# A change to a kernel

A Trainium2 kernel in raw Bass. Each change is traced through the code before it is run; then its result is given, and at the end why.

## The inputs

From the reference program:

~~~python
D_MODEL = 2048
BATCH = 1
SEQ = 256
DEPTH = 1
D_MIX = D_MODEL
D_RNN = D_MIX // 2
RNN_BLOCKS = 16
RNN_BLOCK = D_RNN // RNN_BLOCKS
CONV_WIDTH = 4
LRU_C = 8.0
MLA_HEADS = 8
QK_NOPE = 128
QK_ROPE = 64
V_HEAD = 128
D_ATT = MLA_HEADS * V_HEAD
Q_LORA = 512
KV_LORA = 512
ROPE_THETA = 10000.0
Q_BLOCK = 128
EPS = 1e-6
IN_SPLITS = (D_RNN, D_RNN, Q_LORA, KV_LORA, QK_ROPE, D_ATT)
D_IN = D_RNN + D_RNN + Q_LORA + KV_LORA + QK_ROPE + D_ATT
ADA_SCALE = 0.5
DEPTH_2 = 2
CHUNK = 64
N_A_LAYERS = DEPTH_2 // 2
N_B_LAYERS = DEPTH_2 - N_A_LAYERS
HEAD_DIM = 128
A_HEADS = D_MODEL // (2 * HEAD_DIM)
A_QK_WIDTH = A_HEADS * 2 * HEAD_DIM
A_V_WIDTH = A_HEADS * 2 * HEAD_DIM
B_HEADS = D_MODEL // HEAD_DIM
B_WIDTH = B_HEADS * HEAD_DIM
ROT_DIM = HEAD_DIM // 4
ROPE_THETA_2 = 500000.0
D_FF = 256 * ((8 * D_MODEL // 3 + 255) // 256)
CONV_WIDTH_2 = 3
_drawn_inputs = setup_inputs
def setup_inputs(seed=0):
    out = dict(first_inputs(seed))
    for name, value in second_inputs(seed + 1).items():
        if name != "x":
            out[name + "_2"] = value
    return out
def setup_inputs(seed=0):
    import zlib
    import numpy as np
    out = dict(_drawn_inputs(seed))
    spreads = {}
    factors = {'conv_b': 4.911,
     'b_rg_a': 25.26,
     'b_rg_x': 8.0,
     'q_a_norm': 8.0,
     'kv_a_norm': 8.0,
     'q_norm_nope': 8.0,
     'q_norm_rope': 8.0,
     'k_norm_nope': 8.0,
     'k_norm_rope': 8.0,
     'ffn_norm_g_2': 3.305,
     'a_q_norm_g_2': 3.837,
     'a_k_norm_g_2': 4.109,
     'a_lambda_k2_2': 44.482,
     'a_subln_g_2': 3.412,
     'kv_norm_g_2': 16.426,
     'ffn_conv_b_2': 8.0}
    for name, (base, spread) in spreads.items():
        noise = np.random.default_rng([zlib.crc32(name.encode()), seed]).standard_normal(out[name].shape)
        drawn = base * np.exp(spread * noise) if base else spread * noise
        out[name] = __import__('jax').numpy.asarray(drawn.astype(out[name].dtype))
    for name, factor in factors.items():
        out[name] = (out[name] * factor).astype(out[name].dtype)
    return out
~~~

## The kernel

This version passes the check below. Parts that the changes do not touch are left out, as marked.

~~~python
from contextlib import ExitStack, contextmanager
import numpy as np
import concourse.bass as bass
from concourse import mybir
F32 = mybir.dt.float32
F32R = mybir.dt.float32r
BF16 = mybir.dt.bfloat16
I32 = mybir.dt.int32
ALU = mybir.AluOpType
ACT = mybir.ActivationFunctionType
AX_X = mybir.AxisListType.X
LN_EXP = "natural_log_exp_and_others"
P = 128
TOK = 256
# ... lines 15 to 42 left out
UK = 4
RING = 4
ADA_PARTS = [(0, 2), (2, 2), (4, 2), (6, 2), (8, 4), (12, 2), (14, 2)]
# ... lines 46 to 60 left out
ONE_RING, ONE_SPACE = 8, RING * UK * 512
ONE_SPAN, _at = [], 0
for _n in range(ONE_UNITS):
    _lora = _n < XR_AT and not any(q <= _n < q + 8 for q in QUARTER_AT)
    _size = LORA_COLS if _lora else UK * 256
    if _n == ONE_UNITS - 8:
        _at = ONE_SPACE // 2
    if _at + _size > ONE_SPACE:
# ... lines 69 to 84 left out
VEC = {}
# ... lines 86 to 118 left out
        self.sem, self.n, self.turn, self.per = sem, 0, None, 0
# ... lines 120 to 137 left out
class Tallies:
    def __init__(self, sems):
# ... lines 140 to 149 left out
        self.raw_in, self.unit_split = slots[:RING], slots[RING:]
# ... lines 151 to 161 left out
    def turns(self, eng, count, **per):
        names = SEMAPHORES + [f"{name}{s}" for name in ("raw_in", "unit_split") for s in range(RING)]
        with eng.Fori(0, count) as i:
            start = [t.n for t in self.all]
            for t, name in zip(self.all, names):
                t.turn, t.per = i, per.get(name, 0)
            yield i
            moved = {name: t.n - n for name, t, n in zip(names, self.all, start) if t.n != n}
            assert moved == {k: v for k, v in per.items() if v}, f"a turn moves {moved}"
            for t, n in zip(self.all, start):
                t.n, t.turn = n + t.per * count, None
def splits(units):
    return {f"unit_split{s}": units // RING for s in range(RING)}
FIRST_SEMAPHORES = (
    ["zeroed", "ada_used", "mod_ready", "mod_read", "xm_ready", "half_out", "half_added", "lora_read", "w1_used",
     "one_turned_ready", "one_turned_read", "one_sums_ready", "one_sums_read", "one_sq_ready", "one_rs_ready",
     "one_scores_ready", "one_scores_read", "one_mixed_ready", "one_mixed_read", "one_heads_out", "rgw_zeroed", "pack_in",
     "ada_product"]
    + [f"ada_in{s}" for s in range(ADA_RING)] + [f"w1_in{s}" for s in range(ONE_RING)]
    + [f"bank_read{b}" for b in range(4)] + [f"gate_in{s}" for s in range(RING)])
class FirstBlock:
    def __init__(self, sems):
        (self.zeroed, self.ada_used, self.mod_ready, self.mod_read, self.xm_ready, self.half_out, self.half_added, self.lora_read, self.w1_used,
         self.turned_ready, self.turned_read, self.sums_ready, self.sums_read, self.sq_ready, self.rs_ready,
         self.scores_ready, self.scores_read, self.mixed_ready, self.mixed_read, self.heads_out, self.rgw_zeroed,
         self.pack_in, self.ada_product, *slots) = [Tally(s) for s in sems]
        self.ada_in, slots = slots[:ADA_RING], slots[ADA_RING:]
        self.w1_in, slots = slots[:ONE_RING], slots[ONE_RING:]
        self.bank_read, self.gate_in = slots[:4], slots[4:]
def ada_on_tensor(n):
    return n % KT >= ADA_SHARED.get(n // KT, KT)
def ada_taken(n):
    mine = ada_on_tensor(n)
    return sum(1 for m in range(n + 1) if ada_on_tensor(m) == mine)
N_VECTORS = len(VEC_ROWS) - 1 + 2 + 3 + 1
FIRST_PACK = 6
# ... lines 198 to 204 stand in the diff
        at = VEC[name]
        if name in ("q_norm_rope", "k_norm_rope"):
            for e in range(2):
                yield at // P, (at % P, 1, e * ROPE), t[name]
            continue
        src = t[name]
        if name == "conv_w":
            src = src.rearrange("l j (f p) -> (l j f) p", p=P)
        elif len(src.shape) == 1:
            src = src.rearrange("(f p) -> f p", p=P)
        else:
            src = src.rearrange("l (f p) -> (l f) p", p=P)
        yield at // P, (at % P, rows, 0), src
    for first, src in ((VEC_CONV_W, t["ffn_conv_w_2"].rearrange("l j (f p) -> (l j f) p", p=P)),
                       (VEC_CONV_B, t["ffn_conv_b_2"].rearrange("l (f p) -> (l f) p", p=P))):
        done, rows = 0, src.shape[0]
        while done < rows:
            n = min(rows - done, P - (first + done) % P)
            yield (first + done) // P, ((first + done) % P, n, 0), src[done:done + n, :]
            done += n
def program(nc, t, out, consts):
    ctx = ExitStack()
    with ctx:
        sems = [ctx.enter_context(nc.semaphore(n)) for n in SEMAPHORES]
        sems += [ctx.enter_context(nc.semaphore(f"{name}{s}")) for name in ("raw_in", "unit_split") for s in range(RING)]
        first_sems = [ctx.enter_context(nc.semaphore(n)) for n in FIRST_SEMAPHORES]
        def flat(tile):
            return tile.rearrange("p a b -> p (a b)")
        def sb(name, shape, dt=F32):
            return ctx.enter_context(nc.sbuf_tensor(name, [P, *shape], dt))
        def begin_at(name, step):
            skip = (step - nc.sbuf_base) % 256
            if skip:
                sb(name, [skip // 4])
# ... lines 239 to 246 stand in the diff
        epsc, tiny = sb("epsc", [1]), sb("tiny", [1])
        identb = sb("identb", [P], BF16)
        causalb = sb("causalb", [P], BF16)
        chunkb = sb("chunkb", [P], BF16)
        vcol = sb("vcol", [PACKS * P])
        mod = sb("mod", [48])
        cosA, sinA = sb("cosA", [TOK]), sb("sinA", [TOK])
        sp8 = sb("sp8", [3, 8])
        small = sb("small", [48])
        S = [sb(f"S{e}", [2, TOK]) for e in range(2)]
        positions = S[0].bitcast(I32)
        LR = nc.alloc_sbuf_tensor_at("LR", [P, 2, 2, 3 * P], F32R, offset=nc.sbuf_base - 4 * TOK * 4)
        sq = [sb(f"sq{e}", [2, TOK]) for e in range(2)]
        rs = sb("rs", [2, TOK])
# ... lines 261 to 270 stand in the diff
        half = nc.alloc_sbuf_tensor_at("half", [P, KT, TOK], F32, offset=xs_at + KT * TOK * 4)
        gate_sum = nc.alloc_sbuf_tensor_at("gate_sum", [P, GATE_COLS], F32, offset=xs_at + KT * TOK * 4)
        ys = nc.alloc_sbuf_tensor_at("ys", [P, GROUP, 2 * TOK], F32R, offset=base)
        class Overlay:
            def __init__(self, prefix, start):
                self.prefix, self.at = prefix, start
            def __call__(self, name, shape, dt=F32):
# ... lines 278 to 286 stand in the diff
        xc = nc.alloc_sbuf_tensor_at("xc", [P, 4, 2, TOK], F32, offset=base + 8 * TOK * 4)
        ri = nc.alloc_sbuf_tensor_at("ri", [P, 4, 2, 2 * TOK], F32, offset=base + 16 * TOK * 4)
        o = Overlay("pro_", tail)
        xrow = o("xrow", [2, D])
        ada = o("ada", [2 * D])
        packs = o("packs", [PACKS, P])
        o = Overlay("one_", tail)
        rgw = o("rgw", [2, 8, P])
        p1 = [o(f"p{e}", [3 * P]) for e in range(2)]
        pT1 = [o(f"pT{e}", [3 * P]) for e in range(2)]
        qn, kn = o("qn", [8, TOK]), o("kn", [8, TOK])
        v1 = o("v", [2, HEADS * V_DIM])
        qpe = o("qpe", [4, TOK])
        ssq = sb("ssq", [2, TOK])
        rx, rxT = sb("rx", [TOK]), sb("rxT", [2])
        kpe = sb("kpe", [TOK])
        cos1, sin1 = sb("cos1", [TOK]), sb("sin1", [TOK])
        xrp = sb("xrp", [2, 3 + TOK])
        ones_r = sb("ones_r", [P], F32R)
        tri_r = sb("tri_r", [P], F32R)
        o = Overlay("two_", tail)
        qA, kA, vA = o("q", [2, TOK]), o("k", [2, TOK]), o("v", [2, TOK])
        pA, wA, wTA = o("p", [2, 3 * P]), o("w", [3 * P]), o("wT", [3 * P])
        oA = o("o", [2, TOK])
        qturn, kturn = o("qturn", [2, TOK]), o("kturn", [2, TOK])
        o = Overlay("three_", tail)
        LB = [o(f"L{e}", [3 * P]) for e in range(2)]
# ... lines 314 to 320 stand in the diff
        ob = [o(f"ob{e}", [2, TOK]) for e in range(2)]
        acc = [ctx.enter_context(nc.psum_tensor(f"acc{b}", [P, 2, 512], F32)) for b in range(2)]
        sums = ctx.enter_context(nc.psum_tensor("sums", [P, 512], F32))
# ... lines 324 to 329 stand in the diff
        def bank(b):
            return acc[b // 2][:, b % 2, :]
        def unit_tiles(n):
            return w1[:, ONE_SPAN[n][0]:ONE_SPAN[n][0] + UK * 256].rearrange("p (k n) -> p k n", k=UK)
        def lora_rows(n):
            return w1[:, ONE_SPAN[n][0]:ONE_SPAN[n][0] + LORA_COLS]
        def col(name, k=0):
            at = VEC[name] + k
            return vcol[:, at:at + 1]
        def both(tile):
            return tile[:, :].unsqueeze(1).to_broadcast([P, 2, TOK])
        def two(bank):
            return bank[:, :].rearrange("p (a b) -> p a b", a=2)
        block = ctx.enter_context(nc.Block())
        @block.sync
        def _(sp):
            T = Tallies(sems)
            F = FirstBlock(first_sems)
            unit = [FIRST_SLOT]
            def load(*pieces):
                s = unit[0] % RING
                if unit[0] < RING + FIRST_SLOT:
                    sp.wait_ge(T.gate_used.sem, GATE_LOADS - RING + s + 1)
                else:
                    sp.wait_ge(*T.unit_split[s].next())
                unit[0] += 1
                for to, src in pieces:
                    sp.dma_start(to(raw[:, s, :]), src).then_inc(T.raw_in[s].sem, UNIT // len(pieces))
            def tiles(w, row, cols, rows=UK):
                return w[row:row + rows * P, cols].rearrange("(k p) n -> p k n", p=P)
            def whole(slot):
                return slot.rearrange("p (k n) -> p k n", k=UK)
            def pair(w, cols, blocks=KT, row=0):
                for k in range(0, blocks, UK):
                    n = min(UK, blocks - k)
                    load((lambda slot, n=n: slot[:, 0:n * 256].rearrange("p (k n) -> p k n", k=n),
                          tiles(w, row + k * P, cols, n)))
# ... lines 367 to 371 left out
            def ada_load(part, r):
                n = ada_loads[0]
                ada_loads[0] += 1
                k0, kn = ADA_PARTS[part]
# ... lines 376 to 378 left out
                sp.dma_start(aring[:, n % ADA_RING, 0:2 * kn * P].rearrange("p (s c) -> p s c", s=2),
                             w_ada[r * P:(r + 1) * P, 0:2 * D].rearrange("p (s c) -> p s c", s=2)[:, :, k0 * P:(k0 + kn) * P])\
# ... lines 381 to 392 left out
            def pair_load(col0, u):
                one_load((unit_tiles, tiles(w_in, u * UK * P, slice(col0, col0 + 256))))
            def quarter_load(i, u):
                pair_load((XR + 256 * i) if i < 4 else (GR + 256 * (i - 4)), u)
            def gate_load():
                n = gate_loads[0]
                gate_loads[0] += 1
                if n >= RING:
                    sp.wait_ge(T.gate_used.sem, n - RING + 1)
                r, c = n % KT, 2 * D + (n // KT) * GATE_COLS
                sp.dma_start(raw[:, n % RING, :], w_ada[r * P:(r + 1) * P, c:c + GATE_COLS])\
                  .then_inc(F.gate_in[n % RING].sem, 16)
# ... lines 405 to 439 left out
            for m, name in enumerate(("w_rg_a", "w_rg_x")):
                for b in range(2):
                    r = slice(64 * b, 64 * b + 64)
# ... lines 443 to 463 left out
            def output_product(w, row=0, blocks=KT):
                per = 2 * -(-blocks // UK)
                with T.turns(sp, 4, **splits(per)) as i:
                    for e in range(2):
                        pair(w, bass.ds(i * 512 + e * 256, 256), blocks, row)
            def woven_product(w):
                for rows in (range(0, KT - UK, UK), range(KT - UK, KT, UK)):
                    for e in range(2):
                        for k in rows:
                            load((whole, tiles(w, k * P, slice(e * 256, e * 256 + 256))))
# ... lines 474 to 477 left out
            for n in range(8):
                cols = slice(n * 256, (n + 1) * 256)
                pair(w_out, cols)
# ... lines 481 to 492 left out
                for e in range(2):
                    for part in range(3):
                        pair(qkv, bass.ds(i * 512 + (part * D + e * 256), 256))
            woven_product(t["a_w_o_2"][0])
            ffn(0)
            for w, at in ((t["b_w_kv_2"], 0), (t["b_w_kv_2"], D), (t["b_w_q_2"][0], 0)):
                with T.turns(sp, B_HEADS // 4, **splits(8)) as i:
                    for e in range(2):
                        pair(w, bass.ds(i * 512 + (at + e * 256), 256))
            woven_product(t["b_w_o_2"][0])
            ffn(1)
        @block.gpsimd
        def _(pool):
            F = FirstBlock(first_sems)
            for k0, kn in ADA_PARTS:
                pool.memset(ada[:, 2 * P * k0:2 * P * (k0 + kn)], 0.0).then_inc(F.zeroed.sem, 1)
            pool.wait_ge(F.turned_ready.sem, 1 + KT // 4 + 1)
            pool.memset(rgw[:, :, :, :], 0.0).then_inc(F.rgw_zeroed.sem, 1)
        @block.tensor
        def _(pe):
            T = Tallies(sems)
            F = FirstBlock(first_sems)
            units, pairs = [FIRST_SLOT], [0]
            def next_acc():
                a = acc[pairs[0] % 2]
                if pairs[0] >= 2:
                    pe.wait_ge(*T.acc_read.next())
                else:
                    take(2 * pairs[0], 2 * pairs[0] + 1)
                pairs[0] += 1
                return a
            def unit_product(a, right, k0, blocks, before=None, tokens_out=False):
                s = units[0] % RING
                units[0] += 1
                pe.wait_ge(*T.unit_split[s].next())
# ... lines 528 to 543 stand in the diff
            def pair(right, blocks=KT, before=None, after=None, acc_wait=True, tokens_out=False):
                a = next_acc()
                for n, k0 in enumerate(range(0, blocks, UK)):
                    unit_product(a, right, k0, blocks, before, tokens_out)
                    if after:
                        after(n)
            def feature_sums(src, weights, out, first=True, last=True):
                for e in range(2):
                    mm = pe.matmul(out, weights, src[:, e, :], start=first and e == 0, stop=last and e == 1)
                return mm
            pe.wait_ge(*T.const_in.next(16))
            pe.wait_ge(T.c_in.sem, 16)
            pe.transpose(turned[:, 0:KT], packs[0:KT, 0, :], cst[0:KT, 0:KT]).then_inc(F.turned_ready.sem, 1)
            pe.wait_ge(F.zeroed.sem, len(ADA_PARTS))
            for b in range(4):
                pe.matmul(bank(b), ident, ada[:, 2 * D - 512:2 * D], start=True, stop=False)
            pe.wait_ge(*T.x_in.next(16))
            pe.wait_ge(T.dve_step.sem, 1)
            for g in range(KT // 2 + 1):
                if g < KT // 2:
                    out, ready, read = ((turned, F.turned_ready, F.turned_read), (scores, F.scores_ready, F.scores_read))[g % 2]
                    if g != 1:
                        pe.wait_ge(*read.next())
                    for e in range(2):
                        for m in range(2):
                            at = 256 * e + P * m
                            mm = pe.transpose(out[:, at:at + P], xrow[:, m, (2 * g + e) * P:(2 * g + e + 1) * P], ident)
                    mm.then_inc(ready.sem, 1)
                if g:
                    pe.wait_ge(*F.sq_ready.next())
                    feature_sums(sq[(g - 1) % 2], ones[:, :], sums[:, 0:TOK], g == 1, g == KT // 2)\
                        .then_inc(F.sums_ready.sem, 1)
            def turn_packs(first, last):
                pe.wait_ge(*F.turned_read.next())
                for n, k in enumerate(range(first, last)):
# ... lines 579 to 590 left out
            def mod_columns(part):
                pe.wait_ge(F.ada_used.sem, ada_taken(KT * part + ADA_SHARED.get(part, KT) - 1))
                pe.wait_ge(F.mod_read.sem, part)
                k0, kn = ADA_PARTS[part]
# ... lines 595 to 597 left out
                for n in range(2 * kn):
                    c, at = KT * (n // kn) + k0 + n % kn, (2 * k0 + n) * P
                    if part in ADA_SHARED:
                        mm = pe.matmul((scores, sums)[part][:, n * P:n * P + WIDE], ada[:, at:at + P], ones[:, 0:WIDE],
                                       start=False, stop=n == 2 * kn - 1)
                    else:
                        mm = pe.matmul(mixed[:, c:c + 1], ada[:, at:at + P], ones[:, 0:1], start=True, stop=True)
# ... lines 605 to 626 left out
            def two_tiles(out, right, k0, tokens_out=False, after=None):
                w = unit_tiles(one_unit())
                for j in range(2):
                    for k in range(UK):
                        x = right[:, k0 + k, :]
# ... lines 632 to 711 left out
            def latent_scores(hd):
                pe.wait_ge(*F.scores_read.next())
                r = ROPE * (hd % 2)
                for m in range(2):
                    q, w = slice(m * P, m * P + P), P * (m + 1)
                    at = m * P
                    pe.matmul(scores[:, at:at + w], qn[:, hd, q], kn[:, hd, 0:w], start=True, stop=False)
                    pe.matmul(scores[:, at:at + w], qpe[r:r + ROPE, hd // 2, q], kpe[r:r + ROPE, 0:w], start=False, stop=False)
                    mm = pe.matmul(scores[:, at + w - P:at + w], identb[:, :], causalb[:, :], start=False, stop=True)
# ... lines 721 to 727 left out
            def weigh(e, value, wT):
                at = e * TOK
                pe.matmul(mixed[:, at:at + TOK], value(0), wT[:, 0:TOK], start=True, stop=False)
                return pe.matmul(mixed[:, at + P:at + TOK], value(1), wT[:, TOK:TOK + P], start=False, stop=True)
# ... lines 732 to 774 left out
            def attention(slot):
                at = slot - 2
                if at % 2 == 0 and 0 <= at < 16:
                    latent_scores(at // 2)
                if at % 2 == 0 and 2 <= at < 18:
                    latent_turn(at // 2 - 1)
                if at >= 5 and (at - 5) % 4 == 0:
                    latent_out((at - 5) // 4)
# ... lines 783 to 838 left out
            def woven_product(meanwhile):
                T.lo_out.n += KT // 2
                ready, right = T.lo_out.n, lambda k: ys[:, k, :]
# ... lines 842 to 846 left out
                for k0 in range(0, KT - UK, UK):
                    unit_product(one, right, k0, KT)
                    meanwhile(0, k0 + UK)
                other = next_acc()
                for k0 in range(0, KT - UK, UK):
                    unit_product(other, right, k0, KT, before=lambda k: meanwhile(1, k))
                unit_product(one, right, KT - UK, KT, before=gated)
                unit_product(other, right, KT - UK, KT)
                with T.turns(pe, 3, acc_read=2, **splits(2 * KT // UK)):
                    for e in range(2):
                        pair(right)
            def residual_product(blocks=KT, stored=False, tiles=2, gates=None, meanwhile=None):
                T.lo_out.n += blocks // tiles
                ready = T.lo_out.n
                out = gates or {0: 2 // tiles, blocks - 2: 0}
                def gated(k):
                    if meanwhile and k >= blocks - 3:
# ... lines 864 to 866 left out
                def turn_out(e):
                    pe.wait_ge(*T.res_ready.next())
                    pe.wait_ge(*T.turned_read.next())
                    for j in range(2):
                        for m in range(2):
                            at = m * TOK + j * P
                            mm = pe.transpose(turned[:, at:at + P], fin[e][:, j, m * P:m * P + P], ident)
                    mm.then_inc(T.turned_ready.sem, 1)
                def two_pairs(first):
                    for e in range(2):
# ... lines 877 to 881 left out
                        pair(lambda k: ys[:, k, :], blocks, before=gated if first and e == 0 else None, after=after)
                per = dict(acc_read=2, **splits(2 * -(-blocks // UK)))
# ... lines 884 to 894 left out
            def diff_scores(c):
# ... lines 896 to 898 left out
                for m in range(2):
                    at, w = m * P, P * (m + 1)
                    pe.matmul(scores[:, at:at + w], qA[:, c, m * P:m * P + P], kA[:, c, 0:w], start=True, stop=False)
                    mm = pe.matmul(scores[:, at + w - P:at + w], identb[:, :], chunkb[:, :], start=False, stop=True)
# ... lines 903 to 955 left out
            def ffn(last):
# ... lines 957 to 961 left out
                for g in range(2):
# ... lines 963 to 968 left out
                    residual_product(GROUP, stored=g == 1 and last, tiles=1)
# ... lines 970 to 1011 left out
                        if n == 0 and not first:
                            stick_out()
                        if n == 0 and not (first and e == 0):
                            stick_scores()
                        if n == 3 and not (first and e == 0):
                            stick_sums(1)
                    def at_tile(k):
                        if k == 3 * UK + 1:
                            stick_sums(0)
                    pair(lambda k: xs[:, k, :], before=normed if first and e == 0 else at_tile, after=after)
            two_query_pairs(True)
            with T.turns(pe, B_HEADS // 4 - 1, **splits(8), acc_read=2, scores_read=2, turned_read=2,
                         weights_ready=4, mixed_read=6, probs_out=4):
                two_query_pairs(False)
            def last_heads(e, k):
                if (e, k) in ((0, UK), (1, 8)):
                    stick_out()
                if (e, k) == (0, UK):
                    stick_scores()
                if (e, k) in ((0, 3 * UK), (1, 4)):
                    stick_sums(e)
            woven_product(last_heads)
            ffn(True)
        @block.scalar
        def _(act):
            T = Tallies(sems)
            F = FirstBlock(first_sems)
            hi_count = [FIRST_SLOT]
            f = nc.scalar.activation
            def hi(n=1):
                for _ in range(n):
                    s = hi_count[0] % RING
                    act.wait_ge(*T.raw_in[s].next(UNIT))
                    if hi_count[0] >= RING + FIRST_SLOT:
                        act.wait_ge(*T.unit_used.next())
# ... lines 1047 to 1053 stand in the diff
                f(to[0], to[1], ACT.Copy).then_inc(T.hi_out.sem, 1)
            def root(width, n, to=None):
                act.wait_ge(*T.sums_ready.next())
                r = flat(rs[:, :, :])[:, 0:width] if to is None else to
                f(r, sums[:, 0:width], ACT.Ln, scale=1.0 / n, bias=epsc[:, 0:1]).then_inc(*T.sums_read.one())
                act.wait_ge(T.sums_read.sem, T.sums_read.now())
                f(r, r, ACT.Exp, scale=-0.5).then_inc(T.rs_ready.sem, 1)
            norms = [0]
            def norm_splits(n):
                for _ in range(n):
                    g = norms[0] % (KT // 2)
                    norms[0] += 1
                    split((xs[:, 2 * g:2 * g + 2, 0:TOK], tmp[g % 2][:, :, :]))
            act.preload_act_table(ACT.Silu)
            act.wait_ge(*F.turned_ready.next())
            f(small[:, 8:24], turned[:, 0:KT], ACT.Silu).then_inc(*F.turned_read.one())
            def vector_load(pack, part, src, landed):
                act.dma_start(packs[part[0]:part[0] + part[1], pack, part[2]:part[2] + src.shape[1]], src)\
                   .then_inc(landed.sem, 16)
            vectors = list(vector_loads(t))
            for v in vectors[:FIRST_PACK]:
                vector_load(*v, F.pack_in)
            act.preload_act_table_set(LN_EXP)
            for g in range(KT // 2):
                here, ready, read = ((turned, F.turned_ready, F.turned_read), (scores, F.scores_ready, F.scores_read))[g % 2]
                act.wait_ge(*ready.next())
                if g >= 2:
                    act.wait_ge(*F.sums_ready.next())
                f(flat(sq[g % 2][:, :, :]), here[:, :], ACT.Square).then_inc(F.sq_ready.sem, 1)
                f(flat(h[:, 2 * g:2 * g + 2, :]), here[:, :], ACT.Copy).then_inc(*read.one())
            def root_of(bank_sums, n, to, read, ready):
                f(to, bank_sums, ACT.Ln, scale=1.0 / n, bias=epsc[:, 0:1]).then_inc(*read.one())
                act.wait_ge(read.sem, read.now())
                f(to, to, ACT.Exp, scale=-0.5).then_inc(ready.sem, 1)
            act.wait_ge(*F.sums_ready.next(2))
            root_of(sums[:, 0:TOK], D, rs[:, 0, :], F.sums_read, F.rs_ready)
            def columns(first, last):
                act.wait_ge(*F.turned_ready.next())
                for n, k in enumerate(range(first, last)):
                    r = PACK_ROWS[k]
                    w = f(vcol[:, k * P:k * P + r], turned[:, n * P:n * P + r], ACT.Copy)
# ... lines 1095 to 1104 left out
            for i in range(8):
                act.wait_ge(F.w1_used.sem, QUARTER_AT[0] + i + 1)
                f(flat(half[:, 2 * i:2 * i + 2, :]), (turned, sums)[i % 2][:, :], ACT.Copy).then_inc(F.half_out.sem, 1)
# ... lines 1108 to 1140 left out
            for n, (what, g) in enumerate(U_PAIRS):
# ... lines 1142 to 1150 left out
                else:
                    f(v1[:, :, 256 * g:256 * g + 256], bank(U_BANK[n]).rearrange("p (m c) -> p m c", m=2), ACT.Copy)\
# ... lines 1153 to 1178 left out
            def latent_turned(hd):
                act.wait_ge(*F.turned_ready.next())
                f(pT1[hd % 2][:, :], turned[:, 0:3 * P], ACT.Copy).then_inc(*F.turned_read.one())
            def att_split(it):
                act.wait_ge(F.mixed_read.sem, 4 + it)
                f(ys[:, 8 + 2 * it:10 + 2 * it, 0:TOK], tmp[0][:, :, :], ACT.Copy).then_inc(T.hi_out.sem, 1)
# ... lines 1185 to 1225 left out
            def turned_to(to, width=3 * P):
                act.wait_ge(*T.turned_ready.next())
                f(to, turned[:, 0:width], ACT.Copy).then_inc(*T.turned_read.one())
            def residual_product(units=8, squares=True, stored=False, ahead=0, table=True, woven=False):
                def store(e, at, before):
# ... lines 1231 to 1233 left out
                    act.dma_start(out[0].rearrange("(m p) n -> p m n", p=P)[:, :, at], ob[e][:, :, :])\
                       .then_inc((T.store0, T.store1)[e].sem, 16)
                def two_pairs(first, i=None):
                    for e in range(2):
                        hi(2 if first and woven else units // 2 - (ahead if first and e == 0 else 0))
                        if squares:
                            act.wait_ge(*T.res_ready.next())
                            tiles = slice(2 * e, 2 * e + 2) if first else bass.ds(i * 4 + (4 + 2 * e), 2)
                            f(sq[e][:, :, :], h[:, tiles, :], ACT.Square).then_inc(T.sq_ready.sem, 1)
                            split((xs[:, tiles, 0:TOK], tmp[e][:, :, :]))
                        if stored and first and e == 1:
                            store(0, slice(0, TOK), 16)
# ... lines 1246 to 1251 left out
                per = {f"raw_in{s}": units // RING * UNIT for s in range(RING)}
# ... lines 1253 to 1261 left out
                if stored:
                    store(1, slice(7 * TOK, 8 * TOK), 4 * 16)
# ... lines 1264 to 1280 left out
            def two_heads(first, i=None):
                for e in range(2):
# ... lines 1283 to 1316 left out
                    if live:
                        diff_out_split(slice(0, 2) if first else bass.ds(i * 4 + (2 + 2 * e), 2))
# ... lines 1319 to 1332 left out
            diff_out_split(slice(14, 16))
            residual_product(table=False, woven=True)
            def ffn(last):
# ... lines 1336 to 1344 left out
                for g in range(2):
                    if g == 0:
                        for e in range(2):
                            pair_of_tiles(slice(e, e + 1), e, rooted=e == 0)
# ... lines 1349 to 1355 left out
                    last_one = g == 1 and last
                    residual_product(12, squares=g == 1 and not last, stored=last_one, ahead=RING if last_one else 0)
# ... lines 1358 to 1369 left out
            def stick_high(e):
                act.wait_ge(*T.breaks_ready.next())
                f(LR[:, e, 0, :], LB[e][:, :], ACT.Copy).then_inc(T.breaks_high.sem, 1)
# ... lines 1373 to 1402 left out
                    hi(1)
                    if live:
                        stick_weights(0)
                        stick_weights(1)
            two_query_pairs(True)
            with T.turns(act, B_HEADS // 4 - 1, unit_used=8, scores_ready=2, turned_ready=2, act_step=8, for_dve=4, breaks_ready=4,
                         for_act=4, split_me=2, raw_in0=2 * UNIT, raw_in1=2 * UNIT, raw_in2=2 * UNIT,
                         raw_in3=2 * UNIT) as i:
                two_query_pairs(False, i)
            hi(1)
            stick_breaks(1)
            stick_high(1)
            stick_split(slice(12, 14))
            hi(1)
            stick_weights(0)
            stick_weights(1)
            hi(1)
            stick_split(slice(14, 16))
            T.turned_read.n += B_HEADS // 2
            residual_product(table=False, woven=True)
            ffn(True)
        @block.vector
        def _(dve):
            T = Tallies(sems)
            F = FirstBlock(first_sems)
            pairs = [0]
            tt, ts, stt = dve.tensor_tensor, dve.tensor_scalar, dve.scalar_tensor_tensor
            def step(op):
                op.then_inc(*T.dve_step.one())
            def own(tally=T.dve_step):
                dve.wait_ge(tally.sem, tally.now())
            unit = [FIRST_SLOT]
            def split_units(count=1):
                for _ in range(count):
# ... lines 1437 to 1444 stand in the diff
                pairs[0] += 1
                dve.wait_ge(*T.unit_used.next(units))
                dve.tensor_reduce(out_tiles, a[:, 0:tiles, :].rearrange("p t (b c) -> p t c b", b=2), axis=AX_X, op=ALU.add)\
                    .then_inc(*(T.dve_step if by else T.acc_read).one())
                own(T.dve_step if by else T.acc_read)
                if by == "rows":
                    tt(out_tiles, out_tiles, both(rx), ALU.mult).then_inc(*T.acc_read.one())
                if by == "partitions":
                    for m in range(2):
                        w = ts(out_tiles[:, m, :], out_tiles[:, m, :], rxT[:, m:m + 1], None, ALU.mult)
                    w.then_inc(*T.acc_read.one())
                if by:
                    own(T.acc_read)
            def roots_in():
                dve.wait_ge(*T.rs_ready.next())
            def tokens_roots():
                dve.wait_ge(*T.mixed_ready.next())
                dve.tensor_copy(rxT[:, :], mixed[:, 0:2]).then_inc(*T.mixed_read.one())
                own(T.mixed_read)
            def lo(to, src):
                dve.wait_ge(*T.hi_out.next())
                tt(to[:, :, TOK:2 * TOK], src, to[:, :, 0:TOK], ALU.subtract).then_inc(*T.lo_out.one())
            def norm(value, splits=()):
                for g in range(KT // 2 + 1):
                    if g < KT // 2:
                        if g >= 2:
                            own(T.lo_out)
                        for e in range(2):
                            w = value(2 * g + e, tmp[g % 2][:, e, :])
                        w.then_inc(*T.split_me.one())
                    if g:
                        if g == KT // 2:
                            own(T.split_me)
                        lo(xs[:, 2 * g - 2:2 * g, :], tmp[(g - 1) % 2][:, :, :])
# ... lines 1479 to 1492 left out
            def ada_rows(part, r0, r1):
                k0, kn = ADA_PARTS[part]
                here = ada[:, 2 * P * k0:2 * P * (k0 + kn)]
# ... lines 1496 to 1502 left out
            def modulated(part):
                k0, kn = ADA_PARTS[part]
                b_ada = vcol[:, VEC["b_ada"]:VEC["b_ada"] + 2 * KT]
                here = [tile.rearrange("p (s k) -> p s k", s=2)[:, :, k0:k0 + kn]
# ... lines 1507 to 1512 left out
                tt(*here, ALU.add).then_inc(*F.mod_read.one())
                own(F.mod_read)
                scales = mod[:, KT + k0:KT + k0 + kn]
                step(ts(scales, scales, 1.0, None, ALU.add))
                own()
                for k in range(k0, k0 + kn):
# ... lines 1519 to 1522 left out
            def normed_tiles(g):
                two_tiles = slice(2 * g, 2 * g + 2)
                step(tt(xm[:, two_tiles, :], h[:, two_tiles, :], rs[:, 0, :].unsqueeze(1).to_broadcast([P, 2, TOK]), ALU.mult))
# ... lines 1526 to 1536 left out
            def quarter_out(q, i):
                dve.wait_ge(F.w1_used.sem, QUARTER_AT[q] + i + 1)
                here = half[:, 2 * i:2 * i + 2, :]
                tt(here, two((turned, sums)[i % 2]), here, ALU.add).then_inc(F.half_added.sem, 1)
# ... lines 1541 to 1544 left out
            tt(small[:, 0:1], col("a_lambda_q1_2"), col("a_lambda_k1_2"), ALU.mult)
            tt(small[:, 1:2], col("a_lambda_q2_2"), col("a_lambda_k2_2"), ALU.mult).then_inc(*T.cols_ready.one())
# ... lines 1547 to 1561 left out
            step(ts(turns_of[:, :, :], turns_of[:, :, :], ROUND, ROUND, ALU.add, ALU.subtract))
# ... lines 1563 to 1591 left out
            step(tt(s_, e_, p_, ALU.mult))
            ada_rows(3, 2, 3)
            own()
            step(tt(s2, s_, s_, ALU.mult))
# ... lines 1596 to 1616 left out
            step(tt(small[:, 4:5], small[:, 3:4], small[:, 2:3], ALU.subtract))
# ... lines 1618 to 1635 left out
            def rotate(x, m, turned_x, cos, sin, ready, read):
                dve.wait_ge(*ready.next())
                tt(m, turned_x, sin, ALU.mult).then_inc(*read.one())
                step(tt(x, x, cos, ALU.mult))
                own()
                return tt(x, x, m, ALU.add)
# ... lines 1642 to 1654 left out
            def rnn_in(it):
# ... lines 1656 to 1662 left out
                tt(xrp[:, :, 3:3 + TOK], out.rearrange("p (a b) -> p a b", a=2), half[:, 2 * it:2 * it + 2, :], ALU.add)\
# ... lines 1664 to 1689 left out
            def gate_row():
# ... lines 1691 to 1695 left out
                dve.wait_ge(F.gate_in[n % RING].sem, 16 * (n // RING + 1))
                c = small[:, 8 + r:9 + r]
                if r == 0:
                    w = ts(gate_sum[:, :], raw[:, n % RING, :], c, None, ALU.mult)
                else:
                    own(T.gate_used)
                    w = stt(gate_sum[:, :], raw[:, n % RING, :], c, gate_sum[:, :], ALU.mult, ALU.add)
# ... lines 1703 to 1745 left out
            def rnn_squares(it):
# ... lines 1747 to 1749 left out
                step(tt(a2[:, :, :], a, a, ALU.mult))
# ... lines 1751 to 1754 left out
                step(tt(ix, ix, xc[:, it, :, :], ALU.mult))
            def rnn_scan(it):
# ... lines 1757 to 1759 left out
                step(tt(ix, ix, one_minus[it][:, :, :], ALU.mult))
# ... lines 1761 to 1765 left out
            def att_out(g):
                dve.wait_ge(F.bank_read[GA_BANK[g]].sem, GA_READ[g])
                dve.wait_ge(*F.mixed_ready.next())
                tt(tmp[0][:, :, :], two(mixed), S[0][:, :, :], ALU.mult).then_inc(*F.mixed_read.one())
            def att_lo(it):
                lo(ys[:, 8 + 2 * it:10 + 2 * it, :], tmp[0][:, :, :])
            def rnn_gate(i):
                dve.wait_ge(F.w1_used.sem, GR_AT + i + 1)
                here = half[:, 8 + 2 * i:10 + 2 * i, :]
                tt(here, two(bank(GR_BANK[i])), here, ALU.add).then_inc(F.bank_read[GR_BANK[i]].sem, 1)
            def rnn_out(i):
                dve.wait_ge(*T.for_dve.next())
                own()
                tt(S[1][:, :, :], xc[:, i, :, :], half[:, 8 + 2 * i:10 + 2 * i, :], ALU.mult).then_inc(*T.split_me.one())
# ... lines 1780 to 1811 left out
            tt(mod[:, 2 * KT:3 * KT], sums[:, 0:KT], vcol[:, VEC["b_ada"] + 2 * KT:VEC["b_ada"] + 3 * KT], ALU.add)\
# ... lines 1813 to 1816 left out
            def residual_product(blocks=KT, gain=None, stored=False, gated=False, first_splits=4, woven=False):
                units = -(-blocks // UK)
                def two_pairs(first, i=None, final=False):
                    for e in range(2):
# ... lines 1821 to 1825 left out
                        at = 2 * e if first else i * 4 + (4 + 2 * e)
                        def ds(start, n):
                            return slice(start + at, start + at + n) if first or final else bass.ds(start + at, n)
# ... lines 1829 to 1833 left out
                        else:
                            w = tt(fin[e][:, :, :] if stored else h[:, tiles, :], h[:, tiles, :], S[e][:, :, :], ALU.add)
                        w.then_inc(*T.res_ready.one())
                        if gain is not None:
# ... lines 1838 to 1844 left out
                            else:
                                w = tt(ssq[:, :, :], ssq[:, :, :], sq[e][:, :, :], ALU.add)
# ... lines 1847 to 1861 left out
            def head_turn(x, turned_x):
                here, m = x[0:ROT, :, :], tmp[1][0:ROT, :, :]
                dve.wait_ge(*T.turn_in.next(32))
                tt(m, turned_x[0:ROT, :, :], both(sinA)[0:ROT, :, :], ALU.mult)
                step(tt(here, here, both(cosA)[0:ROT, :, :], ALU.mult))
                own()
                tt(here, here, m, ALU.add).then_inc(*T.heads_out.one())
            def diff_weights():
# ... lines 1870 to 1873 left out
                for m in range(2):
                    part = slice(m * P, m * P + (m + 1) * P)
# ... lines 1876 to 1878 left out
                for m in range(2):
                    part = slice(m * P, m * P + (m + 1) * P)
                    w = stt(wA[:, part], pA[:, 1, part], small[:, 38 + m:39 + m], wA[:, part], ALU.mult, ALU.add)
                w.then_inc(*T.weights_ready.one())
            def diff_out(turn=None, last=False):
# ... lines 1884 to 1890 left out
                tt(sq[0][:, 0, :], sq[0][:, 0, :], sq[0][:, 1, :], ALU.add).then_inc(*T.out_squares.one())
                if turn:
                    turn()
                if turn or last:
# ... lines 1895 to 1902 left out
            def two_heads(first, i=None):
                for e in range(2):
# ... lines 1905 to 1934 left out
                    if live:
                        diff_out_lo(slice(0, 2) if first else bass.ds(i * 4 + (2 + 2 * e), 2))
# ... lines 1937 to 1947 left out
            diff_out(last=True)
            diff_out_lo(slice(14, 16))
            residual_product(gain=VEC["ffn_norm_g_2"], woven=True)
            def ffn(layer):
# ... lines 1952 to 1955 left out
                def pair_of_tiles(g, ds, e):
# ... lines 1957 to 1967 left out
                    tt(tmp[e][:, 0, :], UG[e][:, 0, 2:2 + TOK], cv[e][:, :], ALU.mult).then_inc(*T.split_me.one())
# ... lines 1969 to 1971 left out
                for g in range(2):
# ... lines 1973 to 1977 left out
                    if skip:
                        for e in range(2):
                            pair_of_tiles(g, lambda start, e=e: slice(start + e, start + e + 1), e)
# ... lines 1981 to 2008 left out
            def stick_breaks(e, bank_read):
# ... lines 2010 to 2016 left out
                tt(ends(a), ends(z), twice(C_CAP), ALU.min)
                dve.tensor_copy(a[:, P:TOK], z[:, P:TOK]).then_inc(*bank_read.one())
                own()
                tt(ends(l), ends(l), twice(C_STRICT), ALU.mult).then_inc(T.breaks_ready.sem, 1)
            def stick_low(e):
                dve.wait_ge(*T.breaks_high.next())
                tt(LR[:, e, 1, :], LB[e][:, :], LR[:, e, 0, :], ALU.subtract).then_inc(*T.weights_ready.one())
            def stick_logs(e):
                dve.wait_ge(*T.mixed_ready.next())
                tt(AB[e][:, :], AB[e][:, :], mixed[:, 0:3 * P], ALU.subtract).then_inc(*T.mixed_read.one())
# ... lines 2027 to 2035 left out
            def two_query_pairs(first, i=None):
                for e in range(2):
                    live = not (first and e == 0)
                    heads = slice(2 * e, 2 * e + 2) if first else bass.ds(i * 4 + (4 + 2 * e), 2)
# ... lines 2040 to 2077 left out
            stick_lo(slice(12, 14))
# ... lines 2079 to 2082 left out
            stick_lo(slice(14, 16))
            residual_product(gain=VEC["ffn_norm_g_2"] + KT, woven=True)
            ffn(1)
            assert T.hi_ready.n == UNITS
# ... lines 2087 to 2101 left out
~~~

## The check

Each version is built for the chip and then run in the instruction-level simulator with its race detector on. The run must end, and the outputs must be finite and agree with the reference within bounds. A version can fail by a data race, a semaphore race, a deadlock, NaN or inf, wrong values, a read of memory that it has not written, or a refusal by the build. The simulator fills memory that was never written with NaN and refuses most reads of bytes that still belong to an earlier tile.

## Change 1, to the kernel above

~~~diff
--- before.py
+++ after.py
@@ -198,7 +198,9 @@
 RES_STAGES = 6
 UNIT = 64
 FIRST_SLOT = 2
-WEIGHTS_STEP, MOVING_STEP = 160, 64
+WEIGHTS_STEP, TILES_STEP, MOVING_SHIFT = 128, 64, 0
+HALF_PAIR = 2 * UK * 256 + 20
+SLOT_PAIR = -(-2 * HALF_PAIR // 64) * 64
 UNITS = 32 + 96 + 32 + 2 * (2 * 88 + 2 * 48) + 96 + 32
 def vector_loads(t):
     for name, rows in VEC_ROWS[1:]:
@@ -239,8 +241,8 @@
         h = sb("h", [KT, TOK])
         begin_at("weights_gap", WEIGHTS_STEP)
         wr_at = nc.sbuf_base
-        wr = sb("wr", [RING, UK, 512], F32R)
-        w1 = nc.alloc_sbuf_tensor_at("w1", [P, ONE_SPACE], F32, offset=wr_at)
+        wr = sb("wr", [2, SLOT_PAIR], F32R)
+        w1 = nc.alloc_sbuf_tensor_at("w1", [P, ONE_SPACE], F32, offset=-(-wr_at // 32) * 32)
         raw = sb("raw", [RING, UK * 256])
         cst = sb("cst", [C_COLS * P + 2])
         ones = sb("ones", [P])
@@ -261,10 +263,11 @@
         tmp = [sb(f"tmp{e}", [2, TOK]) for e in range(2)]
         YS = GROUP * 2 * TOK * 4
         ARENA = 32 * 1024
-        begin_at("slab_gap", MOVING_STEP)
-        slab = ctx.enter_context(nc.sbuf_tensor("slab", [P, YS + ARENA], mybir.dt.uint8))
-        base = nc.sbuf_base - (YS + ARENA)
-        begin_at("stream_gap", MOVING_STEP)
+        begin_at("slab_gap", TILES_STEP)
+        SLAB = YS + 2 * MOVING_SHIFT + ARENA
+        slab = ctx.enter_context(nc.sbuf_tensor("slab", [P, SLAB], mybir.dt.uint8))
+        base = nc.sbuf_base - SLAB
+        begin_at("stream_gap", TILES_STEP)
         xs = sb("xs", [KT, 2 * TOK], F32R)
         xs_at = nc.sbuf_base - KT * 2 * TOK * 4
         xm = nc.alloc_sbuf_tensor_at("xm", [P, KT, TOK], F32, offset=xs_at)
@@ -278,9 +281,9 @@
                 n = 4 if dt != BF16 else 2
                 where = self.at
                 self.at += -(-n * int(np.prod(shape)) // 32) * 32
-                assert self.at <= base + YS + ARENA, (self.prefix, name, self.at - base)
+                assert self.at <= base + SLAB, (self.prefix, name, self.at - base)
                 return nc.alloc_sbuf_tensor_at(self.prefix + name, [P, *shape], dt, offset=where)
-        tail = base + 16 * 2 * TOK * 4
+        tail = base + 16 * 2 * TOK * 4 + 2 * MOVING_SHIFT
         aring = nc.alloc_sbuf_tensor_at("aring", [P, ADA_RING, 1024], F32, offset=base)
         qx = nc.alloc_sbuf_tensor_at("qx", [P, LT, TOK], F32, offset=base)
         kvx = nc.alloc_sbuf_tensor_at("kvx", [P, LT, TOK], F32, offset=base + LT * TOK * 4)
@@ -314,7 +317,7 @@
         AB = [o(f"A{e}", [3 * P]) for e in range(2)]
         qB, kcur, vcur = o("q", [2, TOK]), o("kcur", [2, TOK]), o("vcur", [2, TOK])
         kB, vB = o("k", [B_HEADS, TOK]), o("v", [2, B_HEADS * HD])
-        o = Overlay("ffn_", base + YS)
+        o = Overlay("ffn_", base + YS + 2 * MOVING_SHIFT)
         UG = [o(f"ug{e}", [2, 2 + TOK]) for e in range(2)]
         cv = [o(f"cv{e}", [TOK]) for e in range(2)]
         fin = [o(f"fin{e}", [2, TOK]) for e in range(2)]
@@ -324,6 +327,10 @@
         scores = ctx.enter_context(nc.psum_tensor("scores", [P, 512], F32))
         turned = ctx.enter_context(nc.psum_tensor("turned", [P, 512], F32))
         mixed = ctx.enter_context(nc.psum_tensor("mixed", [P, 512], F32))
+        def slot_of(s):
+            return wr[:, s // 2, 0:2 * HALF_PAIR].rearrange("p (h n) -> p h n", h=2)[:, :, s % 2 * UK * 256:(s % 2 + 1) * UK * 256]
+        def half_of(part, s):
+            return slot_of(s)[:, part, :]
         def const(n, rows=P, cols=P):
             return cst[0:rows, n * P:n * P + cols]
         ident = const(C_IDENT)
@@ -528,16 +535,17 @@
                 for k in range(k0, min(k0 + UK, blocks)):
                     if before:
                         before(k)
-                    w, x, first, last = wr[:, s, k - k0, :], right(k), k == 0, k == blocks - 1
+                    both_halves = slot_of(s)[:, :, (k - k0) * 256:(k - k0 + 1) * 256]
+                    high, low = both_halves[:, 0, :], both_halves[:, 1, :]
+                    x, first, last = right(k), k == 0, k == blocks - 1
                     for j in range(2):
                         cols = slice(j * P, j * P + P)
-                        low = slice(256 + j * P, 256 + j * P + P)
                         if tokens_out:
-                            wide = (a[:, j, :], x[:, cols], w)
-                            short = (a[:, j, 0:256], x[:, low], w[:, 0:256])
+                            wide = (a[:, j, :], x[:, cols], both_halves)
+                            short = (a[:, j, 0:256], x[:, 256 + j * P:256 + j * P + P], high)
                         else:
-                            wide = (a[:, j, :], w[:, cols], x)
-                            short = (a[:, j, 0:256], w[:, low], x[:, 0:TOK])
+                            wide = (a[:, j, :], high[:, cols], x)
+                            short = (a[:, j, 0:256], low[:, cols], x[:, 0:TOK])
                         for ops in ((short, wide) if last else (wide, short)):
                             mm = pe.matmul(*ops, start=first and ops is wide, stop=last and ops is wide)
                 mm.then_inc(T.unit_used.sem, 1)
@@ -1047,7 +1055,7 @@
                     else:
                         act.wait_ge(F.w1_used.sem, ONE_UNITS if s < FIRST_SLOT else ONE_UNITS - 4)
                     hi_count[0] += 1
-                    f(wr[:, s, :, 0:256], raw[:, s, :].rearrange("p (k n) -> p k n", k=UK), ACT.Copy)\
+                    f(half_of(0, s), raw[:, s, :], ACT.Copy)\
                         .then_inc(T.hi_ready.sem, 1)
             def split(to):
                 act.wait_ge(*T.split_me.next())
@@ -1437,8 +1445,7 @@
                     s = unit[0] % RING
                     unit[0] += 1
                     dve.wait_ge(*T.hi_ready.next())
-                    tt(wr[:, s, :, 256:512], raw[:, s, :].rearrange("p (k n) -> p k n", k=UK), wr[:, s, :, 0:256],
-                       ALU.subtract).then_inc(T.unit_split[s].sem, 1)
+                    tt(half_of(1, s), raw[:, s, :], half_of(0, s), ALU.subtract).then_inc(T.unit_split[s].sem, 1)
             def evac(out_tiles, tiles=2, units=4, by=None, split=0):
                 split_units(split)
                 a = acc[pairs[0] % 2]
~~~

### Trace

1. The diff, hunk by hunk.
 - Constants: `WEIGHTS_STEP` goes from 160 to 128. `MOVING_STEP` becomes `TILES_STEP` (64), and `MOVING_SHIFT` = 0, `HALF_PAIR` and `SLOT_PAIR` are new.
 - Allocation: `wr` becomes `[2, SLOT_PAIR]` F32R, and the offset of `w1` is rounded up to 32.
 - - Slab: `SLAB` replaces `YS + ARENA`, and the step of the gaps is renamed.
 - Overlay: its assert, `tail` and the `ffn_` start gain `2 * MOVING_SHIFT`.
 - Views: `slot_of` and `half_of` are added.
 - `unit_product` (tensor queue): operands come from the views.
 - `hi` (scalar) and `split_units` (vector): they write through `half_of`. No semaphore or PSUM bank changes.

2. Sizes. `HALF_PAIR` = 2·4·256 + 20 = 2068 elements. Two halves are 4136, and 4136/64 = 64.6 rounds up to 65, so `SLOT_PAIR` = 4160. `wr` is 8320 elements, 33,280 bytes, where it was 8192 elements, 32,768 bytes. Inside a pair, `slot_of(0)` takes 0–1023 and 2068–3091, and `slot_of(1)` takes 1024–2047 and 3092–4115. Pair 1 starts at 4160, so slots 2 and 3 take 4160–5183, 6228–7251, 5184–6207 and 7252–8275. All eight ranges are disjoint and end before 8320.

3. Does `w1` still lie inside `wr`? `ONE_SPACE` is 4·4·512 = 8192 floats. `begin_at` places `wr` at 128 modulo 256 when the skip is a whole allocation, so rounding to 32 leaves the offset equal to `wr_at`. Even a rounding of 28 bytes would end at 32,796, below 33,280. `raw` therefore stays untouched by `w1`.

4. The handover from `w1` to `wr` is the delicate place, because the slot boundary moved. The last eight units start at `_at = ONE_SPACE // 2`, that is 4096. At 1024 floats each, the first four fill 4096–8191, and the fifth trips `_at + _size > ONE_SPACE`. The wrap body is left out, but a restart at 0 fits the wait in `hi`: `ONE_UNITS if s < FIRST_SLOT else ONE_UNITS - 4`.
 `hi_count` starts at 2. Slots 2 and 3 are written after `ONE_UNITS - 4` uses, and their new range begins at 4160, above the 0–4095 that the last four units occupy. Slots 0 and 1 now reach 4115, which enters the former upper half by 20 floats, but they wait for all `ONE_UNITS`. Could slot 1's tail meet slot 2's data? Slot 2 starts at 4160, past 4115. The early wait therefore still covers every byte it must cover.

5. Steady state. The unit numbers run 2, 3, 4 (slot 0), 5 (slot 1), 6 (slot 2) and so on. From `hi_count` 6 on, `act.wait_ge(*T.unit_used.next())` takes one more use per unit, so unit 6 waits for the use of unit 2, the previous owner of slot 2. The vector engine writes the low half after `hi_ready`, and the tensor queue reads after `unit_split[s]`. In a middle turn of eight units the slots repeat twice, so static `s` remains valid; the last units obey the same waits. Semaphore counts are unchanged.

6. New hazard question: slots 0 and 1 now interleave within a pair, so the tensor engine may read slot 0 (0–1023 and 2068–3091) while the scalar engine writes slot 1's high half (1024–2047). These bytes are disjoint. A checker that judged by bounding ranges would object to the strided read, but `store` in the scalar program already writes column blocks `at` of the same rows of `out` on two semaphores, `store0` and `store1`, with interleaved strides. No printed line orders every pair of them. That is partial evidence for byte-level tracking; the lines between are left out. By memory content no overlap exists.

7. `hi` and `split_units` operands. `half_of(0, s)` is `[P, 1024]`, contiguous, and `raw[:, s, :]` is `[P, UK * 256]` = `[P, 1024]`. Raw column `k*256 + c` lands at `k*256 + c`. The subtract has two SBUF inputs starting at partition 0 and a `[P, 1024]` output in F32R, the dtype written before. Legal, with the same values in another place.

8. `unit_product` values. For k − k0 = 0, `both_halves` is columns 0–255 of both halves; for 3 it is 768–1023. That matches the write layout of step 7.
 With `tokens_out` false, `wide` is `high[:, cols]` against x (512 columns) and `short` is `low[:, cols]` against `x[:, 0:TOK]`: the old `w[:, cols]` and `w[:, low]`. With `tokens_out` true, `wide` moves `[P, 2, 256]`, high then low, into `a[:, j, :]`, which is the old 512-column `w`; `short` uses x at `256 + j*P`, the old `low`, against high. The start and stop conditions are unchanged, and each output stays within one 512-float bank.

9. Is the three-dimensional moving operand legal? It has 2·256 = 512 elements, the Trainium skill's limit for a moving operand. The partition comes from dim 0 alone, and the later step of 2068 elements fits the 16-bit step. It stays inside the row of 8320. The half starts at 8272 bytes, a multiple of 4. Whether the builder compares the ranks of output and moving operand is not printed; the element counts agree. This stays a small risk.

10. Are the padding elements ever read? The 20 after each half, 2048–2067 and 4116–4135, and 4136–4159 per pair belong to no 256-column slice. No NaN can come from them.

11. Names. `high` and `low` are assigned before use, and `both_halves` does not shadow `both`. The two printed users of `MOVING_STEP` are renamed. Other uses of `wr` would have to be in lines the change leaves alone; none is visible.

12. Slab. `MOVING_SHIFT` = 0 makes `SLAB` equal `YS + ARENA`, so `base`, `tail` and the `ffn_` start keep their relative positions. `LR` is taken relative to `sbuf_base` just after `S`, which moves with it.

13. Space. The ring adds 512 bytes; the weights gap changes by −32 or +224, and the slab gap realigns, so growth is 256, 512 or 768 bytes. `C_COLS`, `PACKS` and the opening lines are left out, so the exact total cannot be formed. The growth is small, though the budget looks well used.

14. Weighing. No changed line alters an order or a value. The riskiest new access is slots 0 and 1 reaching past 4096 into `w1`'s upper half, closed by the `ONE_UNITS` wait for `s < FIRST_SLOT`. What remains is a refusal over the three-dimensional operand or over space. The forecast is a pass.

Verdict before the run: it passes the check (chance of passing: 86 in 100).

### Result

The version passed the check. It also gave the right result on a Trainium2 chip.

## Why change 1 passed

A near version failed with a data race:

~~~text
RaceCondition: Single-core race (core 0)
WRITE(wr) without proper synchronization with prior op READ(w1_49) which is PE instruction #898, but this WRITE is only synchronized with PE instructions through #897.
Prior Instruction I-3093 :  PE Matmult wait:S[w1_in5]>=640 out=[dt.float32@acc1_set:[[1024, 128], [1, 256]]] in=[dt.float32@xm_51_set+3072:[[4096, 128], [1, 256]], dt.float32@w1_49_set+3072:[[8192, 128], [1, 128]]] start_tensor_calc=False stop_tensor_calc=False tile_size=(128, 128) tile_position=(0, 0) 
[cut]
~~~

From that version to this one:

~~~diff
--- before.py
+++ after.py
@@ -200,5 +200,6 @@
 FIRST_SLOT = 2
 WEIGHTS_STEP, TILES_STEP, MOVING_SHIFT = 128, 64, 0
-HALF_GAP = 20
+HALF_PAIR = 2 * UK * 256 + 20
+SLOT_PAIR = -(-2 * HALF_PAIR // 64) * 64
 UNITS = 32 + 96 + 32 + 2 * (2 * 88 + 2 * 48) + 96 + 32
 def vector_loads(t):
@@ -241,5 +242,5 @@
         begin_at("weights_gap", WEIGHTS_STEP)
         wr_at = nc.sbuf_base
-        wr = sb("wr", [2, RING * UK * 256 + HALF_GAP], F32R)
+        wr = sb("wr", [2, SLOT_PAIR], F32R)
         w1 = nc.alloc_sbuf_tensor_at("w1", [P, ONE_SPACE], F32, offset=-(-wr_at // 32) * 32)
         raw = sb("raw", [RING, UK * 256])
@@ -327,6 +328,8 @@
         turned = ctx.enter_context(nc.psum_tensor("turned", [P, 512], F32))
         mixed = ctx.enter_context(nc.psum_tensor("mixed", [P, 512], F32))
+        def slot_of(s):
+            return wr[:, s // 2, 0:2 * HALF_PAIR].rearrange("p (h n) -> p h n", h=2)[:, :, s % 2 * UK * 256:(s % 2 + 1) * UK * 256]
         def half_of(part, s):
-            return wr[:, part, s * UK * 256:(s + 1) * UK * 256]
+            return slot_of(s)[:, part, :]
         def const(n, rows=P, cols=P):
             return cst[0:rows, n * P:n * P + cols]
@@ -533,6 +536,6 @@
                     if before:
                         before(k)
-                    tile = slice((s * UK + k - k0) * 256, (s * UK + k - k0 + 1) * 256)
-                    both_halves, high, low = wr[:, :, tile], wr[:, 0, tile], wr[:, 1, tile]
+                    both_halves = slot_of(s)[:, :, (k - k0) * 256:(k - k0 + 1) * 256]
+                    high, low = both_halves[:, 0, :], both_halves[:, 1, :]
                     x, first, last = right(k), k == 0, k == blocks - 1
                     for j in range(2):
~~~

`wr` and `w1` share bytes, and `hi` lets slots 2 and 3 be written early: `ONE_UNITS if s < FIRST_SLOT else ONE_UNITS - 4`. That wait covers only the units up to the last four, so where no other wait orders them those slots must avoid the bytes of the last four `w1` units. With the last eight units starting at `ONE_SPACE // 2` = 4096, the first four of them fill 4096 to 8191. The last four likely restart at 0 and fill 0 to 4095; the wrap body is left out.

In this version slots 2 and 3 lie in pair 1, which starts at `SLOT_PAIR` = 4160, so nothing they write falls below 4096. Slots 0 and 1 reach 4115 but wait for all `ONE_UNITS`.

The near version kept one high part for all four slots: `wr[:, part, s * UK * 256:(s + 1) * UK * 256]`. There slot 2's high half is elements 2048 to 3071 and slot 3's 3072 to 4095, inside the last units. The message reports a `WRITE(wr)` against a PE read of `w1` at `w1_49_set+3072`, ordered only through PE #897 while the read is #898. The bytes decide the overlap (code); the missing order is the message's. The message's patterns count elements (the partition step of `w1` is its row of 8192), so the read takes elements 3072 to 3199, which lie in slot 3's high half and not in slot 2's. The write is therefore likely slot 3's scalar copy in `hi`; the message does not name the slot.

The trace in hindsight. The forecast was right. Step 4 decided it: slots 2 and 3 begin at 4160, above 0 to 4095, while slots 0 and 1 wait for `ONE_UNITS`. The restart at 0 in that step rested on a left-out wrap body; the near version's message, a late `w1` read at element 3072, below 4096, agrees with it. The result settles the doubts of step 6 (interleaved slots in one pair), step 9 (the `[P, 2, 256]` moving operand) and step 13 (space, whose total rested on left-out lines): it built, ran without a race and gave right values, on the chip too.

To carry over. When a buffer that overlays another is re-laid out and some of its slots are released by an earlier wait, recompute each slot's element range, both halves, against the units that the earlier wait leaves unread.
